# A change to a kernel

A Trainium2 kernel in raw Bass. Each change is traced through the code before it is run; then its result is given, and at the end why.

## The inputs

From the reference program:

~~~python
D_MODEL = 1024
BATCH = 1
SEQ = 512
DEPTH = 2
DEC_BATCH = 8
DEC_SEQ = 4
PAST_LEN = 1024
PAGE_SIZE = 128
N_MIXERS = 2
N_NSA = (DEPTH + 1) // 2
N_ML = DEPTH // 2
NSA_HEADS = 16
NSA_KV_HEADS = 4
NSA_HPG = NSA_HEADS // NSA_KV_HEADS
HEAD_DIM = D_MODEL // NSA_HEADS
CMP_LEN = 32
CMP_STRIDE = 16
CMP_HID = HEAD_DIM
SEL_BLK = 64
SEL_TOPK = 16
WINDOW = 512
Q_BLK = 128
FORCE_BONUS = 1e4
NSA_Q_W = NSA_HEADS * HEAD_DIM
NSA_KV_W = NSA_KV_HEADS * HEAD_DIM
NSA_IN = NSA_Q_W + 6 * NSA_KV_W + 3 * NSA_HEADS
ML_HEADS = 8
ML_DQK = D_MODEL // (2 * ML_HEADS)
ML_DV = D_MODEL // ML_HEADS
ML_CHUNK = 64
ML_QK_W = ML_HEADS * ML_DQK
ML_V_W = ML_HEADS * ML_DV
ML_IN = 2 * ML_QK_W + 2 * ML_V_W + 2 * ML_HEADS
D_FF = 4 * D_MODEL
CONV_W = 3
RMS_EPS = 1e-6
MASK_NEG = -1e30
kernel_name = "nsa_mlstm_hybrid_decode_step"
~~~

The reference program's inputs, by name, type and shape:

~~~text
x_prompt: float32 [1, 512, 1024]
x_sample: float32 [8, 4, 1024]
cache_nsa_kv: float32 [1, 80, 128, 4, 4, 64]
cache_nsa_win: float32 [1, 8, 512, 2, 4, 64]
state_mlstm_C: float32 [1, 8, 8, 128, 64]
state_mlstm_n: float32 [1, 8, 8, 64]
state_mlstm_m: float32 [1, 8, 8]
state_ffn_conv: float32 [2, 8, 2, 8192]
page_table: int32 [8, 8]
norm_g: float32 [2, 4, 1024]
w_nsa_in: float32 [1, 1024, 2608]
w_nsa_out: float32 [1, 1024, 1024]
w_cmp1: float32 [1, 2, 32, 64, 64]
w_cmp2: float32 [1, 2, 64, 64]
cmp_pos: float32 [1, 32, 2, 64]
w_ml_in: float32 [1, 1024, 3088]
b_ml_gate: float32 [1, 2, 8]
ml_head_norm: float32 [1, 1024]
w_ml_out: float32 [1, 1024, 1024]
w_ffn_up: float32 [2, 1024, 8192]
ffn_conv_w: float32 [2, 3, 8192]
ffn_conv_b: float32 [2, 8192]
w_ffn_down: float32 [2, 4096, 1024]
~~~

## The kernel

This version passes the check below. Parts that the changes do not touch are left out, as marked.

~~~python
from contextlib import ExitStack
import concourse.bass as bass
import numpy as np
from concourse import mybir
F32 = mybir.dt.float32
I32 = mybir.dt.int32
ALU = mybir.AluOpType
ACT = mybir.ActivationFunctionType
AX = mybir.AxisListType.X
P = 128
D = 1024
KT = D // P
# ... lines 13 to 15 left out
T = SEQ + SMP
# ... lines 17 to 26 left out
NCMP, NCMP_P = 63, 31
# ... lines 28 to 33 left out
SLOT = KT * 256
def tables():
    t, at = {}, {}
    t["ident"] = np.eye(P)
# ... lines 38 to 40 left out
    tq = (np.arange(4)[None, :, None] * P + p[:, None, None]) - (16 * np.arange(NCMP_P) + 31)[None, None, :]
    t["negc"] = np.where(tq >= 0, -tq, NEG).reshape(P, 4 * NCMP_P)
# ... lines 43 to 122 left out
        return M_MOG + 2 * (k - W_ML - 8 + 1)
    return M_MO + 2 * (k - W_MO + 1)
def loaded(k):
    return 16 * (k // RING + Q_LOADS + (AO_LOADS - 1 if k >= W_AO else 0))
def trunk(nc, A, O, at, n_const):
    ctx = ExitStack()
    with ctx:
        def sb(name, width, dt=F32, rows=P):
            return ctx.enter_context(nc.sbuf_tensor(name, [rows, width], dt))
        def sem(name):
            return ctx.enter_context(nc.semaphore(name))
        PS = ctx.enter_context(nc.psum_tensor("PS", [P, 8, 512], F32))
        XT = sb("XT", KT * T)[:, :].rearrange("p (k t) -> p k t", k=KT)
        HTF = sb("HT", KT * T)
        HT = HTF[:, :].rearrange("p (k t) -> p k t", k=KT)
        OT = HT
        CONST = sb("CONST", n_const)
        ring = sb("ring", RING * SLOT)
        R = ring[:, :].rearrange("p (s k c) -> p s k c", s=RING, k=KT)
        NG = sb("NG", 64)
        CW = sb("CW", 384)
        CB = sb("CB", 128)
        HN = sb("HN", 8)
        POS = sb("POS", 32)
        WG = sb("WG", KT * 64)[:, :].rearrange("p (k c) -> p k c", k=KT)
        ones = sb("ones", P)
        eps = sb("eps", 1)
        turn = sb("turn", 4)
        RT = sb("RT", T)
        RR = sb("RR", T)
        PT_I = sb("PT_I", PAGES * NB, I32, 1)
        ARENA = 30900
        arena = sb("arena", ARENA)
        def const(name, dims=None, **kw):
            c, rows, n = at[name]
            ap = CONST[0:rows, c:c + n]
            return ap.rearrange(dims, **kw) if dims else ap
        ident = CONST[:, at["ident"][0]:at["ident"][0] + P]
        def area(start):
            place = [start]
            def take(size, dims=None, rows=P, **kw):
                c = place[0]
                place[0] += size
                assert place[0] <= ARENA, place[0]
                ap = arena[0:rows, c:c + size]
                return ap.rearrange(dims, **kw) if dims else ap
            take.place = place
            return take
        ZT = arena[:, ARENA - KT * T:ARENA].rearrange("p (k t) -> p k t", k=KT)
        SQ = arena[:, 0:KT * T].rearrange("p (k t) -> p k t", k=KT)
        a = area(0)
        KVP = a(4 * KVW, "p (i c) -> p i c", i=4)
        KVS = a(KVW)
        QT = a(KT * T, "p (n t) -> p n t", n=KT)
        KTS = a(4 * T, "p (r g t) -> p r g t", r=2, g=2)
        g_at = a.place[0]
        G = a(5 * 48, "p (i c) -> p i c", i=5)
        GS = a(NB * 3, "p (b c) -> p b c", b=NB)
        W1 = a(2 * 8 * P, "p (c a m) -> p c a m", c=2, a=8)
        W2 = a(2 * HD, "p (c d) -> p c d", c=2)
        BP = a(8)
        CJ = a(16 * 256, "p (l c) -> p l c", l=8)
        ct_at = a.place[0]
        CT = a(3 * 512, "p (s g c j) -> p s g c j", s=3, g=4, c=2)
        T1 = a(512, "p (c g j) -> p c g j", c=2, g=4)
        T2 = a(512, "p (c g j) -> p c g j", c=2, g=4)
        GL = a(512, "p (c g j) -> p c g j", c=2, g=4)
        KCT = a(128, "p (g j) -> p g j", g=2)
        VC = a(256)
        scratch_at = a.place[0]
        B2 = a(2048, "p (s g c) -> p s g c", s=2, g=2)
        BC = a(496, "p (s g i j) -> p s g i j", s=2, g=2, i=4)
        SB = a(4 * 512, "p (s c) -> p s c", s=4)
        PTS = a(4 * 512, "p (s c) -> p s c", s=4)
# ... lines 197 to 202 stand in the diff
        RNG, RHN, RPOS = x_(128), x_(128), x_(256)
        RCW, RCB = x_(384, "p (i c) -> p i c", i=3), x_(128)
        f = area(0)
        YT = f(32 * T, "p (k t) -> p k t", k=32)
        U = f(4 * 562, "p (s c) -> p s c", s=4)
        CV = f(4 * 560, "p (s c) -> p s c", s=4)
        UB = f(64 * 16, "p (c r) -> p c r", c=64)
        UL = f(64 * 18, "p (c r) -> p c r", c=64)
        free0 = f.place[0]
        assert free0 + 2476 <= ARENA - KT * T
        quad = lambda ap: ap.rearrange("p (k t) -> p k t", t=HALF)
        WS = [arena[:, free0:free0 + 1536].rearrange("p (s k c) -> p s k c", s=3, k=4),
              CONST[:, P:P + 1536].rearrange("p (s k c) -> p s k c", s=3, k=4)]
        XS = arena[:, ARENA - KT * T:ARENA - KT * T + 12 * HALF].rearrange("p (s k t) -> p s k t", s=3, k=4)
        z0_ = ARENA - KT * T + 12 * HALF
        P1T = [RT[:, 0:HALF], RT[:, HALF:T]]
        Q7T = [RR[:, 0:HALF], RR[:, HALF:T]]
        Q5T = [arena[:, z0_:z0_ + HALF], arena[:, z0_ + HALF:z0_ + 2 * HALF]]
        u0_ = 32 * T
        YS2 = [quad(arena[:, u0_ + i * 4 * HALF:u0_ + (i + 1) * 4 * HALF]) for i in range(4)]
        YS3 = [quad(HTF[:, i * 4 * HALF:(i + 1) * 4 * HALF]) for i in range(4)]
        YS4 = [[(0, quad(arena[:, u0_ + 16 * HALF:u0_ + 20 * HALF]))],
               [(0, quad(ring[:, SLOT:SLOT + 4 * HALF]))],
               [(0, quad(ring[:, SLOT + 4 * HALF:SLOT + 7 * HALF])),
                (3, quad(arena[:, free0 + 1536:free0 + 1536 + HALF]))],
               [(0, quad(arena[:, free0 + 1536 + HALF:free0 + 1536 + 3 * HALF])),
                (2, quad(CONST[:, P + 1536:P + 1536 + 2 * HALF]))]]
        def y_sum4(kg, k):
            for k0, ap in YS4[kg][::-1]:
                if k >= k0:
                    return ap[:, k - k0, :]
        SI = arena[0:16, KT * T:KT * T + 8192]
        SO = arena[0:18, KT * T:KT * T + 8192]
        YR = arena[:, 13000:13000 + 5 * D].rearrange("p (i c) -> p i c", i=5)
        NP2 = NB // 2
        SELV = [ring[:, b * 2048:(b + 1) * 2048].rearrange("p (g c) -> p g c", g=PAGES) for b in range(2)]
        SELK = [ring[:, (2 + b) * 2048:(3 + b) * 2048].rearrange("p (g c) -> p g c", g=PAGES) for b in range(2)]
        s_ = area(0)
        WBK = [s_(1024, "p (i c) -> p i c", i=4) for _ in range(2)]
        WBV = [s_(1024, "p (i c) -> p i c", i=4) for _ in range(2)]
        SPT = s_(15 * P, "p (j r) -> p j r", j=15)
        assert s_.place[0] <= 4 * KVW
        CJR = ring[:, 0:4096].rearrange("p (l c) -> p l c", l=8)
        def rows_at(n, b):
            return CJ if b == 0 else (CJR if n == 0 else QT[:, :, 0:SEQ])
        KTW = [KTS[:, b, :, 0:SEQ] for b in range(2)]
        s_ = area(scratch_at)
        KTB = [s_(2048, "p (g t) -> p g t", g=2) for _ in range(2)]
        SP_ = s_(1664)
        QB = s_(4 * ROWS, "p (b g r) -> p b g r", b=2, g=2)
        KC2 = [KCT, s_(128, "p (g j) -> p g j", g=2)]
        VC2 = [VC, s_(256)]
        SST, SE = s_(12), s_(60)
        PCN, AT = arena[:, g_at:g_at + 64], arena[:, g_at + 64:g_at + 64 + P]
        OP = CONST[:, P:P + 256]
        m_ = area(0)
        QM = m_(4 * T, "p (n t) -> p n t", n=4)
        KM = m_(4 * T, "p (n t) -> p n t", n=4)
        VA = m_(5 * MLH * (DV + 1), "p (i h v) -> p i h v", i=5, h=MLH)
        OS = m_(KT * T, "p (k t) -> p k t", k=KT)
        NUM = m_(2 * MLH * (DV + 1), "p (s h v) -> p s h v", s=2, h=MLH)
        KW = m_(5 * 512, "p (i h d) -> p i h d", i=5, h=MLH)
        SQH = arena[:, m_.place[0]:m_.place[0] + MLH * DV].rearrange("p (h v) -> p h v", h=MLH)
        IG, LF, BB, MS_, R1, C1, WI, EM = (m_(T, rows=MLH) for _ in range(8))
        RD = m_(512, "p (s c) -> p s c", rows=MLH, s=2)
        EX = m_(512, "p (s h t) -> p s h t", s=2, h=2)
        SM = m_(512, "p (s h t) -> p s h t", s=2, h=2)
        TK = m_(120, "p (i q h) -> p i q h", i=5, q=3)
        DCB = m_(96, "p (h g) -> p h g", h=MLH)
        CS = m_(8 * (DV + 1), "p (n g v) -> p n g v", n=4, g=2)
        MST = m_(8 * 8, "p (q h) -> p q h", q=8)
        MP, DC, GB, DCT = m_(12, rows=MLH), m_(12, rows=MLH), m_(2, rows=MLH), m_(8, rows=MLH)
        DD = m_(96, "p (h g) -> p h g", rows=MLH, h=MLH)
        CT0 = m_(MLH * 4 * (DV + 1), "p (h q v) -> p h q v", h=MLH, q=4)
# ... lines 277 to 321 left out
        s_stg, s_qk, s_tt, s_nm, s_ex, s_sc, s_tp, s_te, s_pv, s_ot, s_nc = (
            sem(n) for n in ("s_stg", "s_qk", "s_tt", "s_nm", "s_ex", "s_sc", "s_tp", "s_te", "s_pv", "s_ot", "s_nc"))
# ... lines 324 to 359 left out
        def unit_width(br, i):
            return NCMP_P if br == 0 else (i + 1) * P
# ... lines 362 to 424 left out
                    sp.wait_ge(s_jp, TURN["a", n, 0, 7] + 1)
                    chunks(n + 1, 0, after[0])
                if n >= 1:
                    sp.wait_ge(s_spv, 2 * n)
                else:
                    sp.wait_ge(s_jp, TURN["a", 0, 1, 7] + 1)
                for b in range(2):
                    selected(SELV[b], 768, pages[b], s_slv[b])
                if after:
                    sp.wait_ge(s_jp, TURN["a", n, 1, 7] + 1)
                    chunks(n + 1, 1, after[1])
                pages = after
        def nsa_pe(pe):
            mm, tr = nc.tensor.matmul, nc.tensor.transpose
            def compress(first, e8, e1, ready):
                ready()
                for a_ in range(8):
                    if not (first and a_ < 2):
                        pe.wait_ge(s_cte, e8 + a_ - 1)
                    elif a_ == 0:
                        pe.wait_ge(s_tke, 5)
                    turn_rows(a_)
                    if a_ >= 1:
                        first_layer(e8, a_ - 1)
                first_layer(e8, 7)
            def turn_rows(a_):
                for gp in range(2):
                    for c in range(2):
                        q = 2 * gp + c
                        last = tr(PS[:, a_ % 2, q * P:(q + 1) * P],
                                  CJ[:, a_, c * 256 + gp * P:c * 256 + (gp + 1) * P], ident)
                last.then_inc(s_ctp, 1)
            def first_layer(e8, a_):
                pe.wait_ge(s_cte, e8 + a_ + 1)
                for c in range(2):
                    last = mm(PS[:, 2 + c, 0:256], W1[:, c, a_, :], CT[:, a_ % 3, :, c, :],
                              start=(a_ == 0), stop=(a_ == 7))
                last.then_inc(s_cm, 1)
            def second_layer(e1):
                pe.wait_ge(s_gl, e1 + 1)
                for g2 in range(2):
                    mm(PS[64 * g2:64 * g2 + 64, 3, 0:2 * NCMP], W2[0:HD, 0, :], GL[0:HD, 0, g2:4:2, 0:NCMP],
                       start=True, stop=True)
                for g in range(4):
                    last = mm(PS[0:NCMP, 3, 128 + g * HD:128 + (g + 1) * HD], GL[0:HD, 1, g, 0:NCMP], W2[0:HD, 1, :],
                              start=True, stop=True)
                last.then_inc(s_kc, 1)
            def prompt_ready():
                pe.wait_ge(s_cjp, 16)
            pe.wait_ge(s_w1, 192)
            pe.wait_ge(s_tke, 5)
            for c in range(2):
                for a_ in range(8):
                    last = mm(PS[:, 4, 2 * c:2 * c + 2], W1[:, c, a_, :], POS[:, 16 * c + a_:16 * c + 16:8],
                              start=(a_ == 0), stop=(a_ == 7))
            last.then_inc(s_bp, 1)
            compress(True, 0, 0, prompt_ready)
            second_layer(0)
            pe.wait_ge(s_kce, 1)
            def scores(p):
                n, i, br = PAIRS[p]
                w = unit_width(br, i)
                if p >= 2:
                    pe.wait_ge(s_tt, 2 * (p - 1))
                for g2 in range(2):
                    rows = slice(64 * g2, 64 * g2 + 64)
                    key = KCT[rows, n // 4, 0:w] if br == 0 else KTS[rows, br - 1, n // 4, 0:w]
                    mm(PS[:, 2 * (p % 2) + g2, 0:w], QT[rows, n, i * P:(i + 1) * P], key, start=True, stop=True)\
                        .then_inc(s_qk, 1)
            def turn_probs(p):
                n, i, br = PAIRS[p]
                for g2 in range(2):
                    u = 2 * p + g2
                    pe.wait_ge(s_sc, u + 1)
# ... lines 499 to 508 stand in the diff
                gp = n // 4
                if p % 12 == 0 and n >= 2:
                    pe.wait_ge(s_ot, n - 1)
                pe.wait_ge(s_te, 2 * p + 2)
                for k in range(1 if br == 0 else i + 1):
                    for g2 in range(2):
                        u = 2 * p + g2
                        out = PS[64 * g2:64 * g2 + 64, 6 + n % 2, i * P:(i + 1) * P]
                        if br == 0:
                            last = mm(out, VC[0:NCMP_P, gp * P + 64 * g2:gp * P + 64 * g2 + 64],
                                      PTS[0:NCMP_P, u % 4, 0:P], start=True, stop=False)
                        else:
                            c0 = 256 + 512 * br + gp * P + 64 * g2
                            last = mm(out, KVP[:, k, c0:c0 + 64], PTS[:, u % 4, k * P:(k + 1) * P],
                                      start=False, stop=(br == 2 and k == i))
                last.then_inc(s_pv, 1)
            for p in range(NP + 3):
                if p < NP:
                    scores(p)
                if 2 <= p < NP + 2:
                    turn_probs(p - 2)
                if p >= 3:
                    values(p - 3)
            pe.wait_ge(s_ot, 8)
            def turn_ready(k):
                if k >= 2:
                    pe.wait_ge(s_jd, TURN_D[k - 2])
                    pe.wait_ge(s_ja, TURN_A[k - 2])
            def copied(k):
                pe.wait_ge(s_jd, TURN_D[k])
                pe.wait_ge(s_ja, TURN_A[k])
            def turn_chunk(n, b, a_):
                k = TURN["a", n, b, a_]
                if a_ == 0:
                    pe.wait_ge(s_cjl[b], 128 * (n + 1))
                turn_ready(k)
                for gp in range(2):
                    for c in range(2):
                        q = 2 * gp + c
                        last = tr(PS[:, k % 2, q * P:(q + 1) * P],
                                  rows_at(n, b)[:, a_, c * 256 + gp * P:c * 256 + (gp + 1) * P], ident)
                last.then_inc(s_jp, 1)
            def hidden(n, b, a_):
                copied(TURN["a", n, b, a_])
                if a_ == 0 and 2 * n + b > 0:
                    pe.wait_ge(s_jo, 2 * n + b)
                    if b == 0:
                        pe.wait_ge(s_kbd, n)
                        pe.wait_ge(s_kba, n)
                for c in range(2):
                    last = mm(PS[:, 2 + c, 0:256], W1[:, c, a_, :], CT[:, (16 * n + 8 * b + a_) % 3, :, c, :],
                              start=(a_ == 0), stop=(a_ == 7))
                last.then_inc(s_f1, 1)
            def turn_keys(n, b, q):
                k = TURN["k", n, b, q]
                if q < 4:
                    pe.wait_ge(s_slk[b], 128 * (n + 1))
                else:
                    pe.wait_ge(s_wbk[b], 16 * (n + 1))
                turn_ready(k)
                for j in range(4):
                    src = (SELK[b][:, 4 * (q % 2) + j, (q // 2) * P:(q // 2 + 1) * P] if q < 4
                           else WBK[b][:, j, (q - 4) * P:(q - 3) * P])
                    last = tr(PS[:, k % 2, j * P:(j + 1) * P], src, ident)
                last.then_inc(s_jp, 1)
            def sample_blocks(n):
                pe.wait_ge(s_gp, n + 1)
                for b in range(2):
                    rows = slice(64 * b, 64 * b + 64)
                    for g2 in range(2):
                        mm(PS[64 * g2:64 * g2 + 64, 2 + b, 0:2 * NCMP], W2[rows, 0, :], GL[rows, 0, g2:4:2, 0:NCMP],
                           start=True, stop=True)
                    for g in range(4):
# ... lines 582 to 620 left out
            def turn_window(p):
# ... lines 622 to 624 left out
                for j in range(4):
                    last = tr(PS[:, k % 2, j * P:(j + 1) * P], SP_[:, 1056 + j * P:1056 + (j + 1) * P], ident)
# ... lines 627 to 629 left out
                tr(PS[0:SMP, k % 2, 0:P], SP_[:, 1568:1600], ident)
                tr(PS[0:NCMP, k % 2, P:2 * P], SP_[:, 1600:1663], ident).then_inc(s_jp, 1)
            def turn_selected(p):
                pe.wait_ge(s_ssc, 3 * p + 3)
                for hf in range(2):
                    k = TURN["t", p, hf]
                    turn_ready(k)
                    for j in range(4):
                        last = tr(PS[:, k % 2, j * P:(j + 1) * P], SP_[:, (4 * hf + j) * P:(4 * hf + j + 1) * P], ident)
# ... lines 639 to 641 left out
                tr(PS[0:SMP, k % 2, 0:P], SP_[:, 1024:1056], ident).then_inc(s_jp, 1)
# ... lines 643 to 668 left out
            def turn_heads(p):
# ... lines 670 to 672 left out
                for gp in range(2):
                    last = tr(PS[:, k % 2, gp * P:(gp + 1) * P], OP[:, gp * P:(gp + 1) * P], ident)
# ... lines 675 to 727 left out
        def nsa_act(act):
# ... lines 729 to 747 left out
            for p in range(NP + 2):
                if p >= 2:
                    n, i, br = PAIRS[p - 2]
                    w = unit_width(br, i)
                    for g2 in range(2):
# ... lines 753 to 755 left out
                        act.wait_ge(s_tp, e + 1)
                        if br == 0:
                            copy(PTS[0:NCMP_P, e % 4, 0:P], PS[0:NCMP_P, 4 + g2, 0:P]).then_inc(s_te, 1)
                        else:
                            copy(PTS[:, e % 4, 0:w], PS[:, 4 + g2, 0:w]).then_inc(s_te, 1)
                if p < NP:
                    n, i, br = PAIRS[p]
                    w = unit_width(br, i)
                    for g2 in range(2):
                        u = 2 * p + g2
                        if p >= 3:
                            act.wait_ge(s_tp, u - 5)
                        act.wait_ge(s_tt, u + 1)
                        nc.scalar.activation(PB[:, u % 6, 0:w], SB[:, u % 4, 0:w], ACT.Exp, scale=-1.0,
# ... lines 770 to 833 left out
                    probs_copy(TURN["w", p], 8)
                    chunk_copy(n, 0, 6)
                    chunk_copy(n, 0, 7)
                else:
                    probs_copy(TURN["w", p], 8)
                    exps(p, 2, 1)
                probs_copy(TURN["t", p, 0], 0)
                act.wait_ge(s_spv, 2 * p + 2)
                copy(OP, PS[:, 6, 0:256]).then_inc(s_oc, 1)
                if more:
                    second_batch(n, p)
                else:
                    heads_copy(p)
        def nsa_dve(dve, chain):
            v = nc.vector
            def compress(first, e8, e1):
                for a_ in range(0, 8, 2):
                    dve.wait_ge(s_ctp, e8 + a_ + 1)
                    if not (first and a_ < 3):
                        dve.wait_ge(s_cm, e8 + a_ - 2)
                    if not (first and a_ == 0):
                        dve.wait_ge(s_cte, e8 + a_)
                    for g2, dst, src in turned(a_, a_ % 2):
                        last = v.tensor_copy(dst, src)
                    last.then_inc(s_cte, 1)
                joined(e8, e1)
            def joined(e8, e1):
                dve.wait_ge(s_cm, e8 + 8)
                for c in range(2):
                    last = v.tensor_copy(T1[0:HD, c, :, 0:NCMP],
                                         PS[HD:P, 2 + c, 0:256].rearrange("p (g j) -> p g j", g=4)[:, :, 1:64])
                last.then_inc(s_t1, 1)
                dve.wait_ge(s_t1, e1 + 1)
                for c in range(2):
                    last = v.tensor_tensor(T2[0:HD, c, :, 0:NCMP],
                                           PS[0:HD, 2 + c, 0:256].rearrange("p (g j) -> p g j", g=4)[:, :, 0:NCMP],
                                           T1[0:HD, c, :, 0:NCMP], ALU.add)
                last.then_inc(s_t2, 1)
            def blocks(e1):
                dve.wait_ge(s_kc, e1 + 1)
                v.tensor_copy(KCT[:, :, 0:NCMP], PS[:, 3, 0:2 * NCMP].rearrange("p (g j) -> p g j", g=2))
                v.tensor_copy(VC[0:NCMP, :], PS[0:NCMP, 3, 128:384]).then_inc(s_kce, 1)
            dve.wait_ge(s_bp, 1)
            v.tensor_copy(BP[0:HD, 4:6], PS[HD:P, 4, 1:4:2])
            chain.link(v.tensor_copy(BP[HD:P, 4:6], PS[0:HD, 4, 0:4:2]))
            v.tensor_tensor(BP[0:HD, 0:2], PS[0:HD, 4, 0:4:2], BP[0:HD, 4:6], ALU.add)
            v.tensor_tensor(BP[HD:P, 0:2], PS[HD:P, 4, 1:4:2], BP[HD:P, 4:6], ALU.add).then_inc(s_bpe, 1)
            compress(True, 0, 0)
            blocks(0)
            dve.wait_ge(s_ge, 5)
            dve.wait_ge(s_kce, 1)
            slopes = const("slopes")
            fc = Chain(dve, s_nc)
            def bias_tables(n):
                for g2 in range(2):
                    sl = slopes[:, 2 * n + g2:2 * n + g2 + 1]
                    v.tensor_scalar(B2[:, n % 2, g2, :], const("negd"), sl, None, ALU.mult)
                    last = v.tensor_scalar(BC[:, n % 2, g2].rearrange("p i j -> p (i j)"), const("negc"), sl, None,
                                           ALU.mult)
                last.then_inc(s_stg, 1)
            def biased(p):
                n, i, br = PAIRS[p]
                w = unit_width(br, i)
                if p % 12 == 0:
                    dve.wait_ge(s_stg, n + 1)
                for g2 in range(2):
                    u = 2 * p + g2
                    if p >= 2:
                        dve.wait_ge(s_ex, u - 3)
                    dve.wait_ge(s_qk, u + 1)
                    v.memset(turn[0:1, 2 * (p % 2) + g2:2 * (p % 2) + g2 + 1], 0.0)
                    bias = BC[:, n % 2, g2, i, :] if br == 0 else B2[:, n % 2, g2, (3 - i) * P:512]
                    v.tensor_tensor_reduce(out=SB[:, u % 4, 0:w], in0=PS[:, 2 * (p % 2) + g2, 0:w], in1=bias,
                                           scale=-1.0, scalar=-FLOOR, op0=ALU.add, op1=ALU.min,
# ... lines 908 to 914 stand in the diff
                    fc.link(v.tensor_scalar(st[:, 1, :], st[:, 1, :], 1e-30, None, ALU.max))
                fc.link(v.reciprocal(st[:, 2, :], st[:, 1, :]))
# ... lines 917 to 924 stand in the diff
            bias_tables(0)
            for p in range(NP + 1):
                if p < NP:
                    biased(p)
                if p >= 1:
                    weighed(p - 1)
                if p % 12 == 6 and p // 12 < 7:
                    bias_tables(p // 12 + 1)
                if p % 12 == 4 and p > 12 and p < NP:
                    heads_out(p // 12 - 1)
            heads_out(7)
            chain.link(v.memset(QB, 0.0))
            dve.wait_ge(s_gsi, 128)
            fc = Chain(dve, s_sc2)
            def chunk_copy(n, b, a_):
                k = TURN["a", n, b, a_]
                if turn_engines(("a", n, b, a_)) == "A":
                    return
                dve.wait_ge(s_jp, k + 1)
                t = 16 * n + 8 * b + a_
                if t >= 3:
                    dve.wait_ge(s_f1, t - 2)
                for g2, dst, src in turned_pair(t, k % 2):
                    if g2 == 1:
                        last = v.tensor_copy(dst, src)
                last.then_inc(s_jd, 1)
            def key_copy(n, b, q):
                k = TURN["k", n, b, q]
                dve.wait_ge(s_jp, k + 1)
                dst = KTB[b][:, q // 2, 0:512] if q < 4 else KTW[b][:, 0, :]
                v.tensor_copy(dst, PS[:, k % 2, :]).then_inc(s_jd, 1)
            def queries(p):
                if p >= 1:
                    dve.wait_ge(s_sqk, 3 * p)
                for gp in range(2):
                    for g2 in range(2):
                        g = 2 * gp + g2
                        rows = slice(64 * g2, 64 * g2 + 64)
                        dst = QB[rows, :, gp, :].rearrange("p b (s g h) -> p g h b s", s=NS, g=4)[:, g]
                        src = QT[rows, 4 * gp:4 * gp + 4, SEQ + 8 * p:SEQ + 8 * p + 8]
                        last = v.tensor_copy(dst, src.rearrange("p h (b s) -> p h b s", b=2))
                last.then_inc(s_qb, 1)
            def batch_joined(n, b):
                dve.wait_ge(s_f1, 16 * n + 8 * b + 8)
                rows, other = (slice(0, HD), slice(HD, P))[::1 - 2 * b]
                part = lambda r, a, z: PS[r, 2:4, 0:256].rearrange("p c (g j) -> p c g j", g=4)[:, :, :, a:z]
                now, later = (T1[rows, :, :, 0:56], T1[rows, :, :, 56:NCMP])
                if b == 0:
                    v.tensor_copy(now, part(other, 8, 64))
                    v.tensor_copy(later, part(other, 1, 8)).then_inc(s_jt, 1)
                    dve.wait_ge(s_jt, 2 * n + b + 1)
                    last = v.tensor_tensor(T2[rows, :, :, 0:NCMP], part(rows, 0, NCMP), T1[rows, :, :, 0:NCMP], ALU.add)
                else:
                    v.tensor_copy(T1[rows, :, :, 0:NCMP], part(other, 0, NCMP)).then_inc(s_jt, 1)
                    dve.wait_ge(s_jt, 2 * n + b + 1)
                    v.tensor_tensor(T2[rows, :, :, 0:56], part(rows, 8, 64), now, ALU.add)
                    last = v.tensor_tensor(T2[rows, :, :, 56:NCMP], part(rows, 1, 8), later, ALU.add)
                last.then_inc(s_jo, 1)
            def heads_copy(p):
                k = TURN["o", p]
                dve.wait_ge(s_jp, k + 1)
                for gp in range(2):
                    last = v.tensor_copy(*head_rows(p, gp, 0, k % 2))
                last.then_inc(s_jd, 1)
            def second_batch(n, heads_of):
                chunk_copy(n, 1, 0)
                for a_ in range(8):
                    if a_ == 3 and heads_of is not None:
                        heads_copy(heads_of)
                    if a_ % 2 == 0:
                        key_copy(n, a_ // 4, a_ % 4)
                    if a_ < 7:
                        chunk_copy(n, 1, a_ + 1)
                queries(n)
# ... lines 999 to 1008 left out
            def share(p, r, br):
# ... lines 1010 to 1012 left out
                v.tensor_scalar(SP_[:, c0:c0 + w], SP_[:, c0:c0 + w], SST[:, 4 * br + 3:4 * br + 4],
                                GS[:, p, br:br + 1], ALU.mult, ALU.mult).then_inc(s_ssc, 1)
# ... lines 1015 to 1023 left out
            def sample_shares(p):
# ... lines 1025 to 1027 left out
                v.tensor_scalar(PCN[:, 0:NCMP], SP_[:, 1600:1663], SST[:, 3:4], None, ALU.mult).then_inc(s_pcn, 1)
                dve.wait_ge(s_pcn, p + 1)
                v.tensor_scalar(SP_[:, 1600:1663], PCN[:, 0:NCMP], GS[:, p, 0:1], None, ALU.mult).then_inc(s_ssc, 1)
            def sample_select(p):
# ... lines 1032 to 1035 left out
                fc.link(v.scalar_tensor_tensor(out=SE[:, 20:37], in0=SE[:, 0:17], scalar=SE[:, 17:18],
                                               in1=const("rank"), op0=ALU.is_le, op1=ALU.mult))
                fc.link(v.tensor_reduce(SE[:, 18:19], SE[:, 20:37], AX, ALU.max))
                fc.link(v.tensor_scalar(SE[:, 40:57], SE[:, 20:37], SE[:, 18:19], NEG, ALU.is_equal, ALU.mult))
# ... lines 1040 to 1110 left out
        def ml_pe(pe):
            mm, tr = nc.tensor.matmul, nc.tensor.transpose
            pe.wait_ge(s_wg, 32)
            pe.wait_ge(s_soe, 16)
            for g in range(2):
                for k in range(KT):
                    if g == 0:
                        pe.wait_ge(s_nrm, 32 + k + 1)
                    for hf in range(2):
                        last = mm(PS[0:MLH, 2 * g + hf, 0:HALF], WG[:, k, 48 + 8 * g:56 + 8 * g],
                                  HT[:, k, hf * HALF:(hf + 1) * HALF], start=(k == 0), stop=(k == KT - 1))
            last.then_inc(s_mm, 1)
            def chunk(bank, r, mc):
                for k in range(KT):
                    for hf in range(2):
                        last = mm(PS[:, bank + hf, 0:HALF], R[:, r, k, mc * P:(mc + 1) * P],
                                  HT[:, k, hf * HALF:(hf + 1) * HALF], start=(k == 0), stop=(k == KT - 1))
# ... lines 1128 to 1136 left out
            for m in range(10):
# ... lines 1138 to 1146 left out
                for k in range(KT):
                    last = mm(PS[0:rows, m % 4, :], HT[:, k, t0:t0 + rows], R[:, r0:r0 + 2, k, :],
                              start=(k == 0), stop=(k == KT - 1))
# ... lines 1150 to 1160 left out
            for i, (t0, rows) in enumerate(TILES):
                for q, row in enumerate((WI, EM, LF)):
                    tr(PS[0:rows, 0, 24 * i + 8 * q:24 * i + 8 * q + 8], row[:, t0:t0 + rows], ident[0:8, 0:8])
            tr(PS[0:NB, 1, 128:136], DC[:, 4:12], ident[0:8, 0:8])
# ... lines 1165 to 1167 left out
            for i, (t0, rows) in enumerate(TILES):
                if i >= 2:
                    pe.wait_ge(s_kwv, i - 1)
                for n in range(4):
                    last = tr(PS[0:rows, 2 + i % 2, n * P:(n + 1) * P], KM[:, n, t0:t0 + rows], ident)
# ... lines 1173 to 1176 left out
            idn = ident[0:8, 0:8]
# ... lines 1178 to 1187 left out
            tr(PS[:, 3, 0:32], NR, ident[0:32, 0:32]).then_inc(s_n0t, 1)
            for h in range(MLH):
                if h >= 2:
                    pe.wait_ge(s_c0e, h - 1)
                for q in range(4):
                    last = tr(PS[:, h % 2, q * P:(q + 1) * P],
                              C0[:, h, 2 * q:2 * q + 2, :].rearrange("p b d -> p (b d)"), ident)
# ... lines 1195 to 1217 left out
            def turn_tile(j):
# ... lines 1219 to 1223 left out
                for h in range(MLH):
                    last = tr(PS[:, 6 + h // 4, (h % 4) * P:(h % 4) * P + rows], NUM[0:rows, j % 2, h, 0:DV],
                              ident[0:rows, 0:rows])
# ... lines 1227 to 1275 left out
            for h2 in range(2):
                rows = slice(64 * h2, 64 * h2 + 64)
                for n in range(4):
                    last = tr(PS[:, h2, n * DQK:(n + 1) * DQK], CS[rows, n, h2, 0:DV], ident[rows, rows])
# ... lines 1280 to 1350 left out
        def ml_dve(dve, chain):
# ... lines 1352 to 1363 left out
            chain.link(v.tensor_tensor_scan(BB, EM, LF, 0.0, ALU.mult, ALU.add))
# ... lines 1365 to 1377 left out
            for view, a_, b_, n, w in ((tiles, 0, 4, 4, P), (sample, 4, 12, NB, NS)):
                tt(view(WI), view(R1), MP[:, a_:b_].unsqueeze(2).to_broadcast([MLH, n, w]), ALU.add)
                chain.link(tt(view(LF), view(C1), DC[:, a_:b_].unsqueeze(2).to_broadcast([MLH, n, w]), ALU.add))
# ... lines 1381 to 1388 left out
            tt(DD, DC.unsqueeze(1).to_broadcast([MLH, MLH, 12]),
               ident[0:8, 0:8].unsqueeze(2).to_broadcast([MLH, MLH, 12]), ALU.mult).then_inc(s_cst2, 1)
# ... lines 1391 to 1397 left out
            for i, (t0, rows) in enumerate(TILES):
                dve.wait_ge(s_ktm, i + 1)
                tt(KW[0:rows, i], PS[0:rows, 2 + i % 2, :].rearrange("p (h d) -> p h d", h=MLH),
                   TK[0:rows, i, 2, :].unsqueeze(2).to_broadcast([rows, MLH, DQK]), ALU.mult).then_inc(s_kwv, 1)
# ... lines 1402 to 1417 left out
            def spread(h):
                if h >= 2:
                    dve.wait_ge(s_cu, h - 1)
                tt(KB[0:SMP, h % 2], KW[0:SMP, 4, h, :].unsqueeze(1).to_broadcast([SMP, NB, DQK]), own, ALU.mult)\
                    .then_inc(s_kb, 1)
            dve.wait_ge(s_mex, 1)
            for h2 in range(2):
                last = tt(SMS[:, h2:8:2, :], EXS[:, h2:8:2, :],
                          PS[0:SMP, 4 + h2, 256:384].rearrange("p (h t) -> p h t", h=4), ALU.mult)
# ... lines 1427 to 1435 left out
            def norm_heads(j):
# ... lines 1437 to 1439 left out
                st = MST[0:rows]
                chain.link(v.scalar_tensor_tensor(out=st[:, 0, :], in0=num[:, :, DV], scalar=-1.0,
                                                  in1=num[:, :, DV], op0=ALU.mult, op1=ALU.max))
                tt(st[:, 0, :], st[:, 0, :], TK[0:rows, i, 1, :], ALU.max)
                for h in range(MLH):
                    last = v.tensor_tensor_reduce(out=SQH[0:rows, h, :], in0=num[:, h, 0:DV], in1=num[:, h, 0:DV],
                                                  scale=1.0, scalar=0.0, op0=ALU.mult, op1=ALU.add,
                                                  accum_out=st[:, 1, h:h + 1])
                chain.link(last)
                chain.link(v.reciprocal(st[:, 2, :], st[:, 0, :]))
                chain.link(tt(st[:, 3, :], st[:, 1, :], st[:, 2, :], ALU.mult))
                tt(st[:, 3, :], st[:, 3, :], st[:, 2, :], ALU.mult).then_inc(s_ms, 1)
                dve.wait_ge(s_mrt, j + 1)
                chain.link(v.reciprocal(st[:, 5, :], st[:, 4, :]))
                chain.link(tt(st[:, 6, :], st[:, 5, :], st[:, 2, :], ALU.mult))
                tt(num[:, :, 0:DV], num[:, :, 0:DV], st[:, 6, :].unsqueeze(2).to_broadcast([rows, MLH, DV]), ALU.mult)\
                    .then_inc(s_hv, 1)
            def gated(j):
# ... lines 1458 to 1460 left out
                for h in range(MLH):
                    v.scalar_tensor_tensor(out=OT[:, h, t0:t0 + rows],
                                           in0=PS[:, 6 + h // 4, (h % 4) * P:(h % 4) * P + rows],
                                           scalar=HN[:, h:h + 1], in1=OS[:, h, t0:t0 + rows],
                                           op0=ALU.mult, op1=ALU.mult).then_inc(s_mo, 1)
            norm_heads(0)
            for h in range(MLH):
                chain.link(tt(C0[:, h], C0[:, h], DCB[:, h, 4:12].unsqueeze(2).to_broadcast([P, NB, DQK]), ALU.mult))
# ... lines 1469 to 1472 left out
            chain.link(tt(N0, N0, DCT.unsqueeze(2).to_broadcast([NB, MLH, DQK]), ALU.mult))
# ... lines 1474 to 1492 left out
            for u in range(16):
# ... lines 1494 to 1500 left out
                for h2 in range(2):
                    rows = slice(64 * h2, 64 * h2 + 64)
                    ps = PS[rows, 2 + u % 2, 260:260 + W129]
                    if c:
                        last = v.scalar_tensor_tensor(out=CS[rows, n, h2, :], in0=CS[rows, n, h2, :],
                                                      scalar=DCB[rows, 2 * n + h2, c:c + 1], in1=ps,
                                                      op0=ALU.mult, op1=ALU.add)
# ... lines 1508 to 1513 left out
                tt(SM[:, u % 2, 0], EX[:, u % 2, 0], PS[:, u % 2, 256:384], ALU.mult)
                tt(SM[:, u % 2, 1], EX[:, u % 2, 1], PS[:, 4 + u % 2, 384:512], ALU.mult).then_inc(s_md2, 1)
# ... lines 1516 to 1521 left out
        def ml_pool(pool):
            g = nc.gpsimd
            pool.wait_ge(s_row, 1)
            for w in range(17):
# ... lines 1526 to 1533 left out
                g.tensor_tensor(RD[:, w % 2, :].rearrange("p (h t) -> p h t", h=k),
                                R1[:, t0:t0 + n].unsqueeze(1).to_broadcast([MLH, k, n]),
                                ident[0:8, hs].unsqueeze(2).to_broadcast([MLH, k, n]), ALU.mult).then_inc(s_rd, 1)
# ... lines 1537 to 1576 left out
        w_dn = [A["w_ffn_down"][i].rearrange("(g k p) c -> g p k c", p=P, k=KT) for i in range(DEPTH)]
# ... lines 1578 to 1658 left out
        def _(pe):
            mm, tr = nc.tensor.matmul, nc.tensor.transpose
            def arrived(k):
                pe.wait_ge(s_w[k % RING], loaded(k))
            def setup():
                pe.wait_ge(s_x, 48)
                for g in range(10):
# ... lines 1666 to 1669 left out
                    for q in range(4):
                        k = 4 * hf + q
                        last = tr(PS[:, g % 8, q * 128:q * 128 + rows], XR[0:rows, i, k * P:(k + 1) * P],
                                  ident[0:rows, 0:rows])
# ... lines 1674 to 1676 left out
                tr(PS[:, 2, 0:64], RNG[0:64, :], ident[0:64, 0:64])
                tr(PS[:, 2, 64:72], RHN[0:8, :], ident[0:8, 0:8])
                for c in range(2):
                    last = tr(PS[:, 2, 72 + 16 * c:88 + 16 * c],
                              RPOS[0:16, c * P:(c + 1) * P], ident[0:16, 0:16])
                last.then_inc(s_xp, 1)
                pe.wait_ge(s_xe, 4)
                for q in range(3):
                    tr(PS[:, 3, q * 128:(q + 1) * 128], RCW[:, q, :], ident)
                tr(PS[:, 3, 384:512], RCB[:, :], ident).then_inc(s_xp, 1)
            def norm_sum(idx):
# ... lines 1688 to 1693 left out
                for c in range(1 if gathered else 4):
                    if not gathered:
                        pe.wait_ge(s_sq, 4 * idx + c + 1)
                    for k in (2 * c, 2 * c + 1):
                        for hf in range(2):
                            last = mm(PS[:, hf, 0:HALF], ones[:, :], SQ[:, k, hf * HALF:(hf + 1) * HALF],
                                      start=(k == 0), stop=(k == (1 if gathered else KT - 1)))
                last.then_inc(s_ss, 1)
            def chunk(bank, lhs, src, normed=None):
                for k in range(KT):
                    if normed is not None:
                        pe.wait_ge(s_nrm, normed + k + 1)
                    for hf in range(2):
                        last = mm(PS[:, bank + hf, 0:HALF], lhs(k), src[:, k, hf * HALF:(hf + 1) * HALF],
                                  start=(k == 0), stop=(k == KT - 1))
                return last
            def project():
                for n in range(8):
# ... lines 1712 to 1716 left out
                    chunk(2 * (n % 4), lambda k: R[:, n // 2, k, (n % 2) * P:(n % 2 + 1) * P], HT,
# ... lines 1718 to 1720 left out
                for pr in range(3):
# ... lines 1722 to 1724 left out
                    for i, (t0, rows) in enumerate(TILES):
                        if m >= 8:
                            pe.wait_ge(s_kve, m - 7)
                        for k in range(KT):
                            last = mm(PS[0:rows, m % 8, :], HT[:, k, t0:t0 + rows], R[:, r0:r0 + 2, k, :],
                                      start=(k == 0), stop=(k == KT - 1))
# ... lines 1731 to 1733 left out
                for i, (t0, rows) in enumerate(TILES):
                    pe.wait_ge(s_kve, m - 7)
                    for k in range(KT):
                        last = mm(PS[0:rows, m % 8, 0:48], HT[:, k, t0:t0 + rows], WG[:, k, 0:48],
                                  start=(k == 0), stop=(k == KT - 1))
# ... lines 1739 to 1742 left out
                for br in range(2):
                    for gp in range(2):
                        for i in range(4):
                            last = tr(PS[:, m % 8, i * P:(i + 1) * P],
                                      KVP[:, i, 512 * (br + 1) + gp * P:512 * (br + 1) + (gp + 1) * P], ident)
                        last.then_inc(s_tk, 1)
                        m += 1
                for br in range(2):
                    for gp in range(2):
                        q = 2 * br + gp
                        last = tr(PS[:, m % 8, q * SMP:(q + 1) * SMP],
                                  KVS[0:SMP, 512 * (br + 1) + gp * P:512 * (br + 1) + (gp + 1) * P],
                                  ident[0:SMP, 0:SMP])
# ... lines 1756 to 1766 left out
            def ffn(l):
                pe.wait_ge(s_sil, 16 * (l + 1))
                for g in range(2):
                    for c in range(32):
                        cc = 32 * g + c
                        last = tr(PS[:, 2 + g, c * 16:(c + 1) * 16], SI[:, cc * P:(cc + 1) * P], ident[0:16, 0:16])
# ... lines 1773 to 1779 left out
                b11 = lambda k: HT[:, k, 0:HALF]
                b21 = lambda k: HT[:, 4 + k, 0:HALF]
                b22 = lambda k: HT[:, 4 + k, HALF:T]
                t1 = lambda k: HT[:, k, HALF:T]
# ... lines 1784 to 1871 left out
            def state_rows(l):
                pe.wait_ge(s_ul, 64 * (l + 1))
                for g in range(16):
                    if g >= 6:
                        pe.wait_ge(s_soe, 16 * l + g - 5)
                    for c in range(4):
                        last = tr(PS[0:18, 2 + g % 6, c * P:(c + 1) * P], UL[:, 4 * g + c, :], ident)
                    last.then_inc(s_sop, 1)
            def turn_back():
                pe.wait_ge(s_nrm, 60)
                pe.wait_ge(s_soe, 32)
                for g in range(10):
# ... lines 1884 to 1889 left out
                    for q in range(4):
                        last = tr(PS[0:rows, g % 8, q * P:(q + 1) * P], XT[:, 4 * hf + q, t0:t0 + rows], ident)
# ... lines 1892 to 1912 left out
        def _(act):
# ... lines 1914 to 1928 left out
            def project():
# ... lines 1930 to 1935 left out
                for i, (t0, rows) in enumerate(TILES):
                    act.wait_ge(s_mm, M_GATE + i + 1)
                    nc.scalar.activation(G[0:rows, i, :], PS[0:rows, (15 + i) % 8, 0:48], ACT.Sigmoid).then_inc(s_ge, 1)
# ... lines 1939 to 2023 left out
        def _(dve):
# ... lines 2025 to 2040 left out
            def scaled(idx, src, dst, add):
# ... lines 2042 to 2056 left out
                for k in range(KT):
                    g = NG[:, 8 * idx + k:8 * idx + k + 1]
                    ins = v.scalar_tensor_tensor(out=dst[:, k, :], in0=src[:, k, :], scalar=g, in1=RR[:, :],
                                                 op0=ALU.mult, op1=ALU.mult)
# ... lines 2061 to 2068 left out
                if add:
                    join(KT - 1)
# ... lines 2071 to 2109 left out
            def token_sums(l):
                dve.wait_ge(s_nrm, 8 * (3 + 4 * l))
                b11, b12, b21, b22 = HT[:, 0:4, 0:HALF], HT[:, 0:4, HALF:T], HT[:, 4:8, 0:HALF], HT[:, 4:8, HALF:T]
# ... lines 2113 to 2130 left out
            def ffn(l):
                cw = CW[:, :].rearrange("p (l j c) -> p l j c", l=2, j=3)
                rest = HALF - SMP
                def second_half(dst, a_, b_):
                    tt(dst[:, 2 + HALF:2 + SEQ], a_[:, 0:rest], b_[:, 0:rest], add)
                    part = lambda ap: ap[:, rest:HALF].rearrange("p (b s) -> p b s", b=NB)
                    return tt(dst[:, 514:562].rearrange("p (b s) -> p b s", b=NB)[:, :, 2:6], part(a_), part(b_), add)
# ... lines 2138 to 2162 left out
                def convolved(g):
                    u = FU * l + g
                    for tap in (1, 0):
                        for ag in range(2):
# ... lines 2167 to 2172 left out
                            v.scalar_tensor_tensor(out=c, in0=U[:, 2 * (g % 2) + ag, tap:tap + 560],
                                                   scalar=cw[:, l, tap, n:n + 1], in1=c, op0=ALU.mult, op1=ALU.add)\
                                .then_inc(s_cva if tap else s_cvd, 1)
                def gated(g):
# ... lines 2177 to 2180 left out
                    tt(y[:, 0:SEQ], ca[:, 0:SEQ], cg[:, 0:SEQ], ALU.mult)
                    tt(y[:, SEQ:T].rearrange("p (b s) -> p b s", b=NB),
                       ca[:, 512:560].rearrange("p (b s) -> p b s", b=NB)[:, :, 2:6],
                       cg[:, 512:560].rearrange("p (b s) -> p b s", b=NB)[:, :, 2:6], ALU.mult).then_inc(s_y, 1)
# ... lines 2185 to 2231 left out
            scaled(0, XT, HT, False)
# ... lines 2233 to 2238 left out
            scaled(2, XT, HT, False)
# ... lines 2240 to 2242 left out
            scaled(4, XT, HT, False)
# ... lines 2244 to 2247 left out
            scaled(6, XT, HT, False)
# ... lines 2249 to 2252 left out
        def _(pool):
# ... lines 2254 to 2271 left out
            pool.dma_start(gsc[:, :], G[0:SMP, 4, :]).then_inc(s_gso, 16)
# ... lines 2273 to 2338 left out
~~~

## The check

Each version is built for the chip and then run in the instruction-level simulator with its race detector on. The run must end, and the outputs must be finite and agree with the reference within bounds. A version can fail by a data race, a semaphore race, a deadlock, NaN or inf, wrong values, a read of memory that it has not written, or a refusal by the build. The simulator fills memory that was never written with NaN and refuses most reads of bytes that still belong to an earlier tile. The race detector takes semaphore waits and drains, with what follows from them, as order. Queue order serves between TensorE's matmuls and transposes, except in the row-tile case below; on another engine it does not order a compute instruction's write after an earlier compute instruction's read, whatever the distance. It also counts as data races, when nothing orders them, two engines on one PSUM bank and 32-partition quadrant, reads included; two matmuls from different row tiles of one tiling mode into one bank and quadrant; and two Pool instructions in which different Q7 cores both read or both write the same 16 partitions, the cores being counted from each operand's start partition. A wait on an engine's compute instruction covers its earlier compute instructions. Most reads of SBUF or PSUM bytes last written under another tensor's name are refused, padding included.

## Change 1, to the kernel above

~~~diff
--- before.py
+++ after.py
@@ -197,6 +197,8 @@
         ST = a(4 * 6, "p (s f g) -> p s f g", s=4, f=3)
         b_ = area(ct_at)
         PB = b_(6 * 512, "p (s c) -> p s c", s=6)
+        b_ = area(ARENA - KT * T)
+        DG = b_(6 * P, "p (s c) -> p s c", s=6)
         x_ = area(0)
         XR = x_(5 * D, "p (i c) -> p i c", i=5)
         x_ = area(12000)
@@ -499,10 +501,11 @@
                     if p >= 1:
                         pe.wait_ge(s_te, u - 1)
                     if br == 0:
-                        last = tr(PS[0:NCMP_P, 4 + g2, 0:P], PB[:, u % 6, 0:NCMP_P], ident)
+                        last = mm(PS[0:NCMP_P, 4 + g2, 0:P], PB[:, u % 6, 0:NCMP_P], DG[:, u % 6, :], start=True, stop=True)
                     else:
                         for k in range(i + 1):
-                            last = tr(PS[:, 4 + g2, k * P:(k + 1) * P], PB[:, u % 6, k * P:(k + 1) * P], ident)
+                            last = mm(PS[:, 4 + g2, k * P:(k + 1) * P], PB[:, u % 6, k * P:(k + 1) * P], DG[:, u % 6, :],
+                                      start=True, stop=True)
                     last.then_inc(s_tp, 1)
             def values(p):
                 n, i, br = PAIRS[p]
@@ -908,7 +911,6 @@
                                            accum_out=ST[:, p % 4, 0, g2:g2 + 1]).then_inc(s_tt, 1)
             def weighed(p):
                 n, i, br = PAIRS[p]
-                w = unit_width(br, i)
                 st = ST[:, p % 4]
                 dve.wait_ge(s_ex, 2 * p + 2)
                 if br == 0:
@@ -917,8 +919,8 @@
                 for g2 in range(2):
                     u = 2 * p + g2
                     c = 24 * (n // 4) + 12 * g2 + 3 * (n % 4) + br
-                    v.tensor_scalar(PB[:, u % 6, 0:w], PB[:, u % 6, 0:w], st[:, 2, g2:g2 + 1],
-                                    G[:, i, c:c + 1], ALU.mult, ALU.mult).then_inc(s_sc, 1)
+                    v.tensor_scalar(DG[:, u % 6, :], ident, st[:, 2, g2:g2 + 1], G[:, i, c:c + 1], ALU.mult, ALU.mult)\
+                        .then_inc(s_sc, 1)
             def heads_out(n):
                 dve.wait_ge(s_pv, 12 * (n + 1))
                 v.tensor_copy(OT[:, n, 0:SEQ], PS[:, 6 + n % 2, :]).then_inc(s_ot, 1)
~~~

### Trace

1. The diff, in order.
   - Hunk 1 adds `DG`, 6 slots of 128 columns, at arena column `ARENA - KT * T`.
   - Hunk 2 turns the probability transposes into matmuls of `PB` against `DG[:, u % 6, :]`, in PSUM banks 4 and 5, with `start=True`.
   - Hunk 3 removes the local `w` in `weighed`.
   - Hunk 4 makes the DVE write `DG` instead of scaling `PB`, still incrementing `s_sc`.

2. Is the new algebra right? The matmul gives lhsT.T @ rhs, so out[key, row] = PB[row, key] times the diagonal of row. That diagonal is `ident` times `st[:, 2]` times the gate, so the old scaling is kept. Output shapes stay 31x128 and 128x128, one bank per g2 with at most 512 columns. `PB` still belongs to u. `DG` is written before PE's `s_sc` wait of u + 1. The two [P,1] scalars are both fp32, and the inputs and output are in SBUF. The arithmetic closes.

3. Does removing `w` leave a user? The rest of `weighed` printed in the diff no longer names it. The gap between hunks 3 and 4 is printed in the base: a max, then a reciprocal on `st`. Neither uses `w`.

4. Which columns is `DG` on? T = 512 + 32 = 544 and KT*T = 4352, so `DG` starts at 30900 - 4352 = 26548 and ends at 27316. The `KVW` line is left out, but `c0` reaches column 1536 of a KVP row, and `take` asserts the total. The other areas through `ST` add to 23192, so 5*KVW is at most 7708. KVW is therefore at least 1536 and at most 1541; six key/value widths of 256 give 1536.

5. Running sum: KVP 6144, KVS 7680, QT 12032, KTS 14208, G 14448, GS 14472, W1 16520, W2 16648, BP 16656, CJ 20752, CT 22288, T1 22800, T2 23312, GL 23824, KCT 23952, VC 24208, B2 26256, BC 26752, SB 28800, PTS 30848, ST 30872. As a cross-check, `PB` is 3072 columns from 20752 and ends at 23824, exactly before KCT, as the passing code needs. So `DG` covers BC from 26548 to 26752 and SB from 26752 to 27316. Both are live in the same loop.

6. By slot: DG 0 is 26548..26676, inside BC's odd-head half. DG 1 is 26676..26804, that is the BC tail and SB slot 0 columns 0..51. DG 2 to 4 are SB slot 0 columns 52..435. DG 5 is SB slot 0 columns 436..511 and SB slot 1 columns 0..51.

7. Does any wait separate these uses? The DVE runs biased(0), biased(1), weighed(0), biased(2), weighed(1). weighed(0) writes DG 1 for u = 1. PE reads it in turn_probs(0), issued at PE trip p = 2 after scores(2).
   - biased(2) at u = 4 writes `SB[:, 0, 0:w]`, w at least 31, so it touches DG 1's bytes.
   - Its waits are `s_ex` >= 1 and `s_qk` >= 5. The first is the exp of u = 0. The second is the first matmul of scores(2), which precedes turn_probs(0) on PE.
   - Neither follows PE's read of DG 1, so PE's read and the DVE's write are unordered. This holds whatever the order of `PAIRS`.

8. A second crossing: weighed(1) waits `s_ex` >= 4 and writes DG 2 over SB slot 0 columns 52..179. biased(2) has just filled slot 0 for u = 4, and ACT reads it for that exp, whose increment brings `s_ex` to 5. Where that pair is at least 128 wide, ACT's read and this write also conflict with no wait between them.

9. Middle trips: bias_tables(1), issued at trip 6, fills the odd BC half, and weighed(6) at trip 7 then writes DG 0 for u = 12 into it. Head 1's block bias would be wrong in value as well. The last trips repeat the same slot crossings. The increment counts of `s_sc`, `s_tp` and `s_te` are unchanged, so no deadlock arises from them.

10. Is slot reuse of `DG` itself safe? u + 6 is three pairs later; biased(p) orders itself by `s_qk` of scores(p), and for weighed(3) biased(4) has already waited on scores(4), after turn_probs(1). Reuse of DG by DG is covered.

11. Weighing: the wrong values would be real, but the unordered PE read and DVE write over SB slot 0 occur in the first pairs, on every schedule of the waits. With the race detector on, a data race is the forecast first failure.

Verdict before the run: it fails with a data race (chance of passing: 2 in 100).

### Result

The version failed with a data race.

~~~text
RaceCondition: Single-core race (core 0)
WRITE(arena) without proper synchronization with prior op WRITE(arena) which is DVE instruction #90, but this WRITE is only synchronized with DVE instructions through #88.
Prior Instruction I-13980 : DVE TensorScalarPtr out=[dt.float32@arena_set+26676:[[30900, 128], [1, 128]]] in=[dt.float32@CONST_set:[[2854, 128], [1, 128]], dt.float32@arena_set+30853:[[30900, 128], [1, 1]], dt.float32@arena_set+14220:[[30900, 128], [1, 1]]] op0=AluOpType.mult reverse0=False op1=AluOpType.mult reverse1=False apply_transpose=False is_tensor_scalar_addr=False is_scalar_tensor_tensor=False is_tensor_tensor_scan=False negate_second_output=False  update:S[s_sc]++1
Current Instruction I-13984 : DVE TENSOR_TENSOR_REDUCE_ADD_MIN out=[dt.float32@arena_set+26752:[[30900, 128], [1, 128]], dt.float32@arena_set+30860:[[30900, 128], [1, 1]]] in=[dt.float32@PS_set:[[4096, 128], [1, 128]], dt.float32@arena_set+24592:[[30900, 128], [1, 128]], 100000000000000000000000000, -1] isa_opcode=174 verify=True op_name=TENSOR_TENSOR_REDUCE_ADD_MIN rd1_en=True subdim=0 shape=CustomDveShape.TTSS imm2=0.0 row=1 perf_max=0 stateful=False 
~~~

## Trying a fix

Step 7 found this crossing: weighed(0) writes `DG` slot 1 at 26676, and biased(2) writes `SB` at 26752 with no ordering wait; the message reports the write/write half. `DG` needs bytes idle throughout the loop: `OT` row 7, with room for four slots.

~~~diff
--- before.py
+++ after.py
@@ -198,6 +198,5 @@
         b_ = area(ct_at)
         PB = b_(6 * 512, "p (s c) -> p s c", s=6)
-        b_ = area(ARENA - KT * T)
-        DG = b_(6 * P, "p (s c) -> p s c", s=6)
+        DG = HTF[:, 7 * T:7 * T + 4 * P].rearrange("p (s c) -> p s c", s=4)
         x_ = area(0)
         XR = x_(5 * D, "p (i c) -> p i c", i=5)
@@ -502,8 +501,8 @@
                         pe.wait_ge(s_te, u - 1)
                     if br == 0:
-                        last = mm(PS[0:NCMP_P, 4 + g2, 0:P], PB[:, u % 6, 0:NCMP_P], DG[:, u % 6, :], start=True, stop=True)
+                        last = mm(PS[0:NCMP_P, 4 + g2, 0:P], PB[:, u % 6, 0:NCMP_P], DG[:, u % 4, :], start=True, stop=True)
                     else:
                         for k in range(i + 1):
-                            last = mm(PS[:, 4 + g2, k * P:(k + 1) * P], PB[:, u % 6, k * P:(k + 1) * P], DG[:, u % 6, :],
+                            last = mm(PS[:, 4 + g2, k * P:(k + 1) * P], PB[:, u % 6, k * P:(k + 1) * P], DG[:, u % 4, :],
                                       start=True, stop=True)
                     last.then_inc(s_tp, 1)
@@ -920,5 +919,5 @@
                     u = 2 * p + g2
                     c = 24 * (n // 4) + 12 * g2 + 3 * (n % 4) + br
-                    v.tensor_scalar(DG[:, u % 6, :], ident, st[:, 2, g2:g2 + 1], G[:, i, c:c + 1], ALU.mult, ALU.mult)\
+                    v.tensor_scalar(DG[:, u % 4, :], ident, st[:, 2, g2:g2 + 1], G[:, i, c:c + 1], ALU.mult, ALU.mult)\
                         .then_inc(s_sc, 1)
             def heads_out(n):
~~~

The gate matmuls finish reading `HT` before `s_ge` reaches 5, and heads_out(7) reclaims row 7 only after `s_pv` reaches 96. Four slots suffice: weighed(p) waits for exps that ACT issues after waiting on `s_tp` for pair p - 2. The slots fill columns 3808 to 4320, clear of the sample tail. The remaining risk is a left-out use of `HT` during the loop, which looks unlikely. Chance of passing: 88 in 100.

The patched version passed the check.

The run confirms that row 7 is free during the loop and that four slots pass; the patched version was not run on a chip. The patch cures the fault and adds no wait. It gives up two of six slots, which narrows the reuse distance to two pairs. For every pair but the last, the printed code proves the reuse: `biased(p + 1)` runs before `weighed(p)` and waits for `scores(p + 1)`, which PE issues after `turn_probs(p - 2)`. For the last pair, the forecast's "waiting on `s_tp` for pair p - 2" rests on the left-out line that sets `e`; the printed `s_tp` wait at the exp reaches pair p - 3 only.

## Why change 1 failed

The deciding rule, shown by the message, is that DVE queue order does not order two writes to the same bytes. PE takes the `s_sc` wait for u = 1 in `turn_probs(0)`, after `scores(2)`, so nothing that `biased(2)` waits for follows that increment. Before the change, `weighed` scaled `PB` in place, on bytes apart from `SB` and `BC`.

A chip would be harmed. By the code, `weighed(6)` overwrites part of the head 1 bias from `bias_tables(1)` before the pairs of head 1, from `biased(12)` on, use it, and PE may read a diagonal that `SB` data has replaced.

The trace in hindsight. The forecast was right, and steps 4 to 7 decided it. Step 7 picked the PE read of slot 1 against the `SB` write; the detector reported the DVE write of slot 1 against that same `SB` write. Both follow from the one overlap, so the cause stands though the named partner differs. The operand offsets confirm the sums of step 5 that had to work around the left-out `KVW` line. They also show w = 128 at u = 4, which meets the condition left open in step 8. The bias damage of step 9 follows from the code but was not run on its own; the patched version does not have it, as `DG` has left the arena.

To carry over. When a new buffer is laid over a hand-placed arena, sum the columns of everything live in the same loop. For any shared SBUF bytes that a compute instruction writes again, find a wait or a drain that covers the earlier write as well as its readers, even when both writes are on DVE.
